# A change to a kernel

A Trainium2 kernel in raw Bass. Each change is traced through the code before it is run; then its result is given, and at the end why.

## The inputs

From the reference program:

~~~python
D_MODEL = 1024
BATCH = 1
SEQ = 1024
DEPTH = 1
ATT_HEADS = 6
ATT_HEAD_DIM = 64
ATT_WIDTH = ATT_HEADS * ATT_HEAD_DIM
IDX_HEADS = 4
IDX_DIM = 64
TOPK_MAX = 256
QBLOCK = 32
POOL_GROUPS = 4
POOL_GROUP_DIM = 64
POOL_WIDTH = POOL_GROUPS * POOL_GROUP_DIM
POOL_WINDOWS = (2, 4, 8, 16)
GLA_HEADS = 4
GLA_DK = 48
GLA_DV = 96
GLA_KEY_WIDTH = GLA_HEADS * GLA_DK
GLA_VAL_WIDTH = GLA_HEADS * GLA_DV
GLA_GATE_RANK = 16
GLA_TAU = 16.0
GLA_CHUNK = 64
MIX_WIDTH = ATT_WIDTH + POOL_WIDTH + GLA_VAL_WIDTH
EPS = 1e-6
IN_SPLITS = (
    ATT_WIDTH, ATT_WIDTH, ATT_WIDTH, ATT_WIDTH,
    IDX_HEADS * IDX_DIM, IDX_DIM, IDX_HEADS,
    POOL_WIDTH, POOL_WIDTH,
    GLA_KEY_WIDTH, GLA_KEY_WIDTH, GLA_VAL_WIDTH,
    GLA_GATE_RANK, GLA_VAL_WIDTH,
)
IN_WIDTH = sum(IN_SPLITS)
kernel_name = "hybrid_dsa_pool_gla_parallel"
_drawn_inputs = setup_inputs
def setup_inputs(seed: int = 0) -> dict:
    key = jax.random.key(seed)
    ks = jax.random.split(key, 12)
    f32 = jnp.float32
    x = jax.random.normal(ks[0], (BATCH, SEQ, D_MODEL), f32)
    norm_g = 1.0 + 0.05 * jax.random.normal(ks[1], (DEPTH, D_MODEL), f32)
    w_in = jax.random.normal(ks[2], (DEPTH, D_MODEL, IN_WIDTH), f32) * D_MODEL ** -0.5
    att_q_gain = 1.0 + 0.05 * jax.random.normal(ks[3], (DEPTH, ATT_HEAD_DIM), f32)
    att_k_gain = 1.0 + 0.05 * jax.random.normal(ks[4], (DEPTH, ATT_HEAD_DIM), f32)
    pool_w = jax.random.normal(ks[5], (DEPTH, POOL_GROUPS, POOL_GROUP_DIM, POOL_GROUP_DIM), f32) * POOL_GROUP_DIM ** -0.5
    pool_scale = 1.0 + 0.1 * jax.random.normal(ks[6], (DEPTH, POOL_WIDTH), f32)
    gla_w_gate = jax.random.normal(ks[7], (DEPTH, GLA_GATE_RANK, GLA_KEY_WIDTH), f32) * GLA_GATE_RANK ** -0.5
    gla_b_gate = 0.1 * jax.random.normal(ks[8], (DEPTH, GLA_KEY_WIDTH), f32)
    gla_out_gain = 1.0 + 0.05 * jax.random.normal(ks[9], (DEPTH, GLA_DV), f32)
    w_out = jax.random.normal(ks[10], (DEPTH, MIX_WIDTH, D_MODEL), f32) * MIX_WIDTH ** -0.5
    return {"x": x, "norm_g": norm_g, "w_in": w_in, "att_q_gain": att_q_gain,
            "att_k_gain": att_k_gain, "pool_w": pool_w, "pool_scale": pool_scale,
            "gla_w_gate": gla_w_gate, "gla_b_gate": gla_b_gate,
            "gla_out_gain": gla_out_gain, "w_out": w_out}
def setup_inputs(seed=0):
    import zlib
    import numpy as np
    out = dict(_drawn_inputs(seed))
    spreads = {}
    factors = {'att_q_gain': 8.0,
     'att_k_gain': 8.0,
     'gla_b_gate': 3.658,
     'gla_out_gain': 3.138,
     'pool_scale': 3.318}
    for name, (base, spread) in spreads.items():
        noise = np.random.default_rng([zlib.crc32(name.encode()), seed]).standard_normal(out[name].shape)
        drawn = base * np.exp(spread * noise) if base else spread * noise
        out[name] = __import__('jax').numpy.asarray(drawn.astype(out[name].dtype))
    for name, factor in factors.items():
        out[name] = (out[name] * factor).astype(out[name].dtype)
    return out
~~~

## The kernel

This version passes the check below. Parts that the changes do not touch are left out, as marked.

~~~python
from contextlib import ExitStack
import numpy as np
import concourse.bass as bass
from concourse import mybir
F32 = mybir.dt.float32
F32R = mybir.dt.float32r
BF16 = mybir.dt.bfloat16
U32 = mybir.dt.uint32
I32 = mybir.dt.int32
U8 = mybir.dt.uint8
ALU = mybir.AluOpType
ACT = mybir.ActivationFunctionType
AX = mybir.AxisListType
P = 128
S = 1024
D = 1024
T = S // P
K = D // P
EPS = 1e-6
HEADS, HD = 6, 64
PAIRS = HEADS // 2
IH, IDIM = 4, 64
TOPK = 256
T0 = TOPK // P
TS = T - T0
GH, GK, GV, RANK = 4, 48, 96, 16
GP = 64
TAU = 16.0
CH = 64
WB = 384
NEG = -3.0e38
NEGM = -1.0e30
IDXW = IH * IDIM + IDIM + IH + RANK
C0 = IDXW
CW = 3 * WB
A0 = C0 + CW
AW = 4 * WB
B0 = A0 + AW
BW = 512
WCOLS = B0 + 2 * WB
BLOCK_AT = [0] + [C0 + WB * i for i in range(3)] + [A0 + WB * i for i in range(6)]
BLOCK_W = [IDXW] + [WB] * 8 + [BW - WB]
NBLK = len(BLOCK_W)
NC_UNITS = 3 * T
MOFF = [P * t * (t + 1) // 2 for t in range(T + 1)]
SOFF = [MOFF[t] - MOFF[T0] for t in range(T + 1)]
PADL = 16
CI, CC, CTI, CTS, CON, CCH, CNT, CW1 = 0, 128, 256, 384, 512, 640, 642, 674
CONSTS = 676
class Chain:
    def __init__(self, engine, sem, after_loop_wait=None):
        self.engine, self.sem, self.n, self.off = engine, sem, 0, 0
        self.after_loop_wait = after_loop_wait
    def step(self, ins):
        ins.then_inc(self.sem, 1)
        self.n += 1
    def wait(self):
        self.engine.wait_ge(self.sem, self.off + self.n)
        if self.after_loop_wait and not isinstance(self.off, int):
            self.after_loop_wait(self.engine)
    def link(self, ins):
        self.step(ins)
        self.wait()
    def loop(self, i, stride):
        self.off, self.began, self.stride = i * stride, self.n, stride
    def end(self, rounds):
        assert self.n - self.began == self.stride, (self.n - self.began, self.stride)
        self.off = 0
        self.n += self.stride * (rounds - 1)
def program(nc, d):
    ctx = ExitStack()
    with ctx:
        def sb(name, shape, dt=F32):
            return ctx.enter_context(nc.sbuf_tensor(name, shape, dt))
        def sem(name):
            return ctx.enter_context(nc.semaphore(name))
# ... lines 77 to 91 left out
        neghalf = sb("neghalf", [P, 32])
        qgain = sb("qgain", [P, HD])
        kgain = sb("kgain", [P, HD])
        gain_o = sb("gain_o", [P, GV])
        wg = sb("wg", [RANK + 1, GH * GK])
# ... lines 97 to 109 left out
        nmx = sb("nmx", [P, 3])
        rsum = sb("rsum", [P, PAIRS, T, 2])
        rinv = sb("rinv", [P, PAIRS, T, 2])
        ssq = sb("ssq", [P, 32])
        rqk = sb("rqk", [P, 32])
        kib = 1024
        placed = {}
        def place(items):
            with ExitStack() as layer:
                at = 0
                for name, shape, dt, first in sorted(items, key=lambda x: x[3]):
                    assert first >= at, (name, first, at)
                    if first > at:
                        layer.enter_context(nc.sbuf_tensor(f"gap_{name}", [P, first - at], U8))
                    placed[name] = layer.enter_context(nc.sbuf_tensor(name, shape, dt))
                    size = int(np.prod(shape[1:])) * {F32: 4, F32R: 4, BF16: 2, U8: 1}[dt]
                    at = first + (size + 31) // 32 * 32
                    placed.setdefault("top", 0)
                    placed["top"] = max(placed["top"], at)
        SC, RL, EV, GL = 124 * kib, 141 * kib, 150 * kib, 156 * kib
# ... lines 130 to 153 left out
        place([("wo_hi", [P, K, 512], F32R, 0), ("wo_lo", [P, K, 512], F32R, 16 * kib),
               ("wo_raw", [P, 4, 512], F32, 32 * kib), ("mixA", [P, PAIRS, S], F32, 40 * kib),
               ("kT", [P, 2, 2, S], F32R, 56 * kib), ("v", [P, T, PAIRS * P], F32, 72 * kib),
               ("qT", [P, 2, S], F32R, 88 * kib), ("prob", [P, 3, S], F32, 96 * kib),
               ("oT_a", [P, S], F32, 108 * kib), ("gate", [P, T, PAIRS * P], F32, 112 * kib),
               ("mix_raw", [P, K - PAIRS, S], F32, 124 * kib), ("oT_b", [P, S], F32, 144 * kib),
               ("probT", [P, 2, T, P], F32, 148 * kib),
               ("raw_qk", [P, 2, T, P], F32, GL), ("sq", [P, 2, T, P], F32, GL + 8 * kib),
# ... lines 162 to 170 left out
        xT_raw, x_sum, x_sq, uT, zT, win, rdiag, rstdB, wpd = (
            v_[n] for n in ("xT_raw", "x_sum", "x_sq", "uT", "zT", "win", "rdiag", "rstdB", "wpd"))
        (wo_hi, wo_lo, wo_raw, mixA, qT, kT, prob, probT, v, gate, raw_qk, sq, qk_st, mix_hi, mix_lo, res,
         outb, mix_raw, wo_hi2, wo_lo2) = (v_[n] for n in (
             "wo_hi", "wo_lo", "wo_raw", "mixA", "qT", "kT", "prob", "probT", "v", "gate", "raw_qk", "sq",
             "qk_st", "mix_hi", "mix_lo", "res", "outb", "mix_raw", "wo_hi2", "wo_lo2"))
        oT = [v_["oT_a"], v_["oT_b"]]
        relu_flat = relus[:, :, :].rearrange("p a n -> p (a n)")
        seen = relu_flat.bitcast(U8)
        whole = ctx.enter_context(nc.sbuf_tensor("region", [P, v_["top"]], U8))
        del whole
        pA = ctx.enter_context(nc.psum_tensor("pA", [P, 2, 512], F32))
        pB = ctx.enter_context(nc.psum_tensor("pB", [P, 2, 512], F32))
        p4, p5, p6, p7 = (ctx.enter_context(nc.psum_tensor(f"p{i}", [P, 512], F32)) for i in range(4, 8))
        bank = [pA[:, 0, :], pA[:, 1, :], pB[:, 0, :], pB[:, 1, :], p4[:, :], p5[:, :], p6[:, :], p7[:, :]]
        proj_c = nc.dram_tensor("proj_c", [S, CW], F32).ap()
        proj_a = nc.dram_tensor("proj_a", [S, AW], F32).ap()
        pool_d = nc.dram_tensor("pool_d", [2, P, S], F32).ap()
        gla_d = nc.dram_tensor("gla_d", [3, P, P + S], F32).ap()
        const_in = sem("const_in")
        xT_in = [sem(f"xT_in{i}") for i in range(4)]
        w_in = [sem(f"w_in{k}") for k in range(K)]
        hT_ready, w_ready = sem("hT_ready"), sem("w_ready")
        x_squared, last_added, x_summed, ss_made, ms_ready, rstd_ready = (
            sem(n) for n in ("x_squared", "last_added", "x_summed", "ss_made", "ms_ready", "rstd_ready"))
        idx_made, idx_staged, idx_turned, idx_kept = (
            sem("idx_made"), sem("idx_staged"), sem("idx_turned"), sem("idx_kept"))
        dots_made, dots_relu, dots_added = sem("dots_made"), sem("dots_relu"), sem("dots_added")
        proj_made, proj_kept = sem("proj_made"), sem("proj_kept")
        spilled = [sem(f"spilled{i}") for i in range(4)]
        mask_ready = sem("mask_ready")
        dve_done, act_done, pool_done = sem("dve_done"), sem("act_done"), sem("pool_done")
        gin_in = [sem(f"gin_in{i}") for i in range(2)]
        ggs_ready = sem("ggs_ready")
        ggT_made, z_made, sums_made, qkT_made, att_made, o_made, y_turned = (
            sem(n) for n in ("ggT_made", "z_made", "sums_made", "qkT_made", "att_made", "o_made", "y_turned"))
        ggT_kept, sp_kept, exps_kept, qkT_kept, att_kept, o_kept, y_kept = (
            sem(n) for n in ("ggT_kept", "sp_kept", "exps_kept", "qkT_kept", "att_kept", "o_kept", "y_kept"))
        nl_done, scaled_done, state_done, masked_done, y_done = (
            sem(n) for n in ("nl_done", "scaled_done", "state_done", "masked_done", "y_done"))
        kv_kept, y_out, gla_clear = sem("kv_kept"), sem("y_out"), sem("gla_clear")
        rdiag_ready, rstdB_made, rstdB_ready = sem("rdiag_ready"), sem("rstdB_made"), sem("rstdB_ready")
        wpd_clear, wpd_in = sem("wpd_clear"), sem("wpd_in")
        pf_made, pf_kept, silu_done = sem("pf_made"), sem("pf_kept"), sem("silu_done")
        pooled_done, yb_made, yb_done, yb_out = sem("pooled_done"), sem("yb_made"), sem("yb_done"), sem("yb_out")
        qk_in, v_in, z_in = sem("qk_in"), sem("v_in"), sem("z_in")
        qk_squared, qk_summed, qk_split = sem("qk_squared"), sem("qk_summed"), sem("qk_split")
        qk_normed = sem("qk_normed")
        turned, kept_act, kept_dve, swapped = sem("turned"), sem("kept_act"), sem("kept_dve"), [sem(f"swapped{i}") for i in range(2)]
        logits_made, logits_read, max_ready, prob_done = (
            sem(n) for n in ("logits_made", "logits_read", "max_ready", "prob_done"))
        pv_made, pv_kept, gate_silu, gate_done, mixA_done = (
            sem(n) for n in ("pv_made", "pv_kept", "gate_silu", "gate_done", "mixA_done"))
        passed = sem("passed")
        wo_in = [sem(f"wo_in{i}") for i in range(4)]
        wo_ready = sem("wo_ready")
        mix_in = sem("mix_in")
        mixhi_ready, mixlo_ready, out_made, out_added = (
            sem("mixhi_ready"), sem("mixlo_ready"), sem("out_made"), sem("out_added"))
        res_in = [sem(f"res_in{i}") for i in range(4)]
        out_out = [sem(f"out_out{i}") for i in range(4)]
        block = ctx.enter_context(nc.Block())
        SMALL = 8 * 16
        NU = NC_UNITS + 4 * T
        NDOT = TS * IH
        NBK = NU // 4 * 16
        OUT_ORDER = [3, 4, 5, 6, 7, 0, 1, 2]
        OUT_TILES = [0, 1, 2, 3, 6, 4, 5, 7]
        BEFORE_TURN = [(0, 0), (0, 2), (2, 4), (4, 6), (6, 8), (8, 8), (8, 8), (8, 8)]
        YB_BANK = [1, 3, 6, 7]
        def flat(ap):
            return ap.rearrange("p a n -> p (a n)")
        def tiles(t0, n=1):
            return slice(t0 * P, (t0 + n) * P)
        def idx_kept_after(t):
            return t + 1 if t < T0 else T0 + 2 * (t + 1 - T0)
        def groups(t):
            return [range(a, min(a + 4, t + 1)) for a in range(0, t + 1, 4)]
        STEPS = HEADS * T
        QK_ROUND = 12
        head_group, prob_group, gate_group, plan = {}, {}, {}, []
        group_no = 0
        for i in range(-1, STEPS + 4):
            todo = []
            if i == -1:
                todo += [("head", (0, n)) for n in range(4)]
            elif i // T + 1 < HEADS and 3 <= i % T < 7:
                todo.append(("head", (i // T + 1, i % T - 3)))
            if i > 3 and (i - 3) % (2 * T) == 0:
                todo += [("gate", ((i - 3) // (2 * T) - 1, n)) for n in range(2)]
            if 2 <= i < STEPS + 2:
                todo += [("prob", (i - 2, tuple(grp))) for grp in groups((i - 2) % T)]
            for kind, what in todo:
                {"head": head_group, "prob": prob_group, "gate": gate_group}[kind][what] = group_no + todo.index((kind, what))
            plan.append([(group_no + n, kind, what) for n, (kind, what) in enumerate(todo)])
            group_no += len(todo)
        by_act = [False] * group_no
        for todo in plan:
            for no, kind, what in todo:
                by_act[no] = kind != "gate" and no % 3 == 1
        def wait_kept(engine, no):
            engine.wait_ge(kept_act if by_act[no] else kept_dve, sum(a == by_act[no] for a in by_act[:no + 1]))
        def group_bank(no):
            return bank[(4, 5, 7)[no % 3]]
        def last_prob_group(s):
            return max(no for (step, _), no in prob_group.items() if step == s)
        def alone(engine):
            engine.sem_inc(passed, 1)
        @block.sync
        def _(sp):
            def load_w(n_at, width, k):
                return sp.dma_start(w_raw[:, k, 0:width], d["w"][k * P:(k + 1) * P, n_at:n_at + width])
            sp.dma_start(norm_g[:, :], d["norm_g"]).then_inc(const_in, 16)
            for k in range(K):
                if k >= 4:
                    sp.wait_ge(hT_ready, k - 3)
                    sp.wait_ge(x_squared, k - 3)
                sp.dma_start(xT_raw[:, k % 4, :], d["xT"][k * P:(k + 1) * P, :]).then_inc(xT_in[k % 4], 16)
                load_w(0, BLOCK_W[0], k).then_inc(w_in[k], 16)
            for name, dst in (("const", const[:, :]), ("qgain", qgain[:, :]), ("kgain", kgain[:, :]),
                              ("gain_o", gain_o[:, :]), ("pscale", pscale[:, :]),
                              ("w_gate", wg[0:RANK, :]), ("b_gate", wg[RANK:RANK + 1, :])):
                sp.dma_start(dst, d[name]).then_inc(const_in, 16)
            for t in range(T):
                sp.wait_ge(w_ready, t + 1)
                load_w(BLOCK_AT[1], WB, t).then_inc(w_in[t], 16)
            for k in range(K):
                sp.wait_ge(w_ready, K + k + 1)
                load_w(BLOCK_AT[2], WB, k).then_inc(w_in[k], 16)
            for n in range(1, 4):
                for t in range(T):
                    u = (n - 1) * T + t
                    sp.wait_ge(proj_kept, u + 1)
                    sp.dma_start(proj_c[tiles(t), (n - 1) * WB:n * WB], evac[:, u % 4, :]).then_inc(spilled[u % 4], 16)
                    sp.wait_ge(w_ready, K * (n + 1) + t + 1)
                    load_w(BLOCK_AT[n + 2], WB, t).then_inc(w_in[t], 16)
            for i in range(4):
# ... lines 308 to 333 left out
            for grp in range(4):
                o = HD * (grp % 2)
                sp.dma_start(wpd[o:o + HD, grp // 2, o:o + HD], d["pool_w"][grp]).then_inc(wpd_in, 16)
            def load_qk(p):
                for w in range(2):
                    sp.dma_start(raw_qk[:, w, :, :], proj_a[:, w * WB + p * P:w * WB + p * P + P].rearrange("(t p) n -> p t n", p=P)).then_inc(qk_in, 16)
            sp.wait_ge(w_ready, NBLK * K)
            sp.dma_start(gate[:, :, :], proj_a[:, 3 * WB:4 * WB].rearrange("(t p) n -> p t n", p=P)).then_inc(z_in, 16)
            sp.wait_ge(qk_normed, 1)
            load_qk(1)
            def load_wo(n):
                k, half = n % K, n // K
                if n >= 4:
                    sp.wait_ge(wo_ready, n - 3)
                sp.dma_start(wo_raw[:, n % 4, :], d["w_out"][OUT_ORDER[k] * P:(OUT_ORDER[k] + 1) * P,
                                                            512 * half:512 * half + 512]).then_inc(wo_in[n % 4], 16)
            def swap(h):
                for half in range(2):
                    wait_kept(sp, head_group[h, 1 + 2 * half])
                    cols = slice(512 * half, 512 * half + 512)
                    for a, b in ((0, HD), (HD, 0)):
                        sp.dma_start(kT[a:a + HD, h % 2, 1, cols].bitcast(F32), kT[b:b + HD, h % 2, 0, cols].bitcast(F32)).then_inc(swapped[half], 16)
            swap(0)
            sp.wait_ge(pf_made, 8)
# ... lines 358 to 363 left out
            swap(1)
            sp.wait_ge(qk_normed, 2)
            load_qk(2)
            for n in range(4, 8):
                load_wo(n)
            for h in range(2, HEADS):
                swap(h)
                if h == 2:
                    sp.wait_ge(yb_out, 4 * 16)
                    sp.wait_ge(y_out, (T + 2) * 16)
                    for n in range(K - PAIRS):
                        sp.dma_start(mix_raw[:, n, :], pool_d[n] if n < 2 else gla_d[n - 2, :, P:]).then_inc(mix_in, 16)
                if h == 3:
# ... lines 377 to 381 left out
            def out_at(u):
                return (tiles(OUT_TILES[u]), slice(0, 512)) if u < T else (tiles(u - T), slice(512, 1024))
# ... lines 384 to 393 left out
        def _(pe):
            def project(out, t, buf, width, first_k=0, last_k=K, ready=None):
                for k in range(first_k, last_k):
                    if ready is not None:
                        pe.wait_ge(w_ready, ready + k + 1)
                    for n, (a, w) in enumerate(((hT_hi, w_hi), (hT_hi, w_lo), (hT_lo, w_hi))):
                        last = nc.tensor.matmul(out, a[:, k, tiles(t)], w[:, buf, k, 0:width],
                                                start=(k == 0 and n == 0), stop=(k == K - 1 and n == 2))
                return last
            passes = ((hT_hi, w_hi), (hT_hi, w_lo), (hT_lo, w_hi))
# ... lines 404 to 419 left out
            def piece(n):
                t, k = T - 2 + n // K, n % K
                last = project(bank[t][:, 0:IDXW], t, 0, IDXW, k, k + 1)
                if k == K - 1:
                    last.then_inc(idx_made, 1)
# ... lines 425 to 446 left out
            def dots(n):
                t, h = T0 + n // IH, n % IH
                width = (t + 1) * P
                if n >= 2:
                    pe.wait_ge(dots_relu, n - 1)
                dst = (pA, pB)[n % 2]
                for c in range(0, width, 512):
                    w = min(512, width - c)
                    for m in range(2):
                        last = nc.tensor.matmul(dst[:, c // 512, 0:w], iqT[:, h, (t - T0) * P:(t - T0 + 1) * P],
                                                ikT[:, m, c:c + w], start=(m == 0), stop=(m == 1))
                last.then_inc(dots_made, 1)
            for n in range(1, 4):
                for t in range(T):
                    u = (n - 1) * T + t
                    if n == 1 and t < TS:
                        for h in range(IH):
                            dots(t * IH + h)
                    if u >= 2:
                        pe.wait_ge(proj_kept, u - 1)
                    project(bank[4 + u % 2][:, 0:WB], t, n % 2, WB, ready=n * K if t == 0 else None).then_inc(proj_made, 1)
            pe.wait_ge(dots_relu, NDOT)
            pe.wait_ge(gla_clear, 1)
# ... lines 470 to 534 left out
            with pe.Fori(0, 2) as it:
                for b in range(2):
                    for t in range(T):
                        pe.wait_ge(proj_kept, it * 16 + (NC_UNITS + 8 * b + t - 1))
                        project(bank[4 + t % 2][:, 0:WB], t, b, WB, ready=it * 16 + K * (4 + b) if t == 0 else None).then_inc(proj_made, 1)
                        if t == 0:
                            gla(7, it * 4 + (2 * b - 1), 1, None)
# ... lines 542 to 547 left out
            for u in range(8):
# ... lines 549 to 570 left out
                last.then_inc(pf_made, 1)
            def turn(no, kind, what):
                if no >= 3:
                    wait_kept(pe, no - 3)
                if kind == "head":
                    (h, n), w = what, what[1] % 2
# ... lines 577 to 579 left out
                elif kind == "prob":
                    sources = [prob[:, what[0] % 3, kt * P:(kt + 1) * P] for kt in what[1]]
                    pe.wait_ge(prob_done, what[0] + 1)
                else:
                    p, n = what
                    sources = [gate[:, 4 * n + i, p * P:(p + 1) * P] for i in range(4)]
                    pe.wait_ge(gate_done, p + 1)
                for n, src in enumerate(sources):
                    last = nc.tensor.transpose(group_bank(no)[:, n * P:(n + 1) * P], src, ident)
# ... lines 589 to 639 left out
            def out(t, k, w_hi_, w_lo_):
                for n, (a, w) in enumerate(((mix_hi, w_hi_), (mix_hi, w_lo_), (mix_lo, w_hi_))):
                    last = nc.tensor.matmul(bank[t], a[:, k, tiles(t)], w[:, k, :],
                                            start=(k == 0 and n == 0), stop=(k == K - 1 and n == 2))
                return last
            for k in range(K):
# ... lines 646 to 648 left out
                for t in OUT_TILES:
# ... lines 650 to 655 left out
                    if k == 0 and t in (4, 5, 7):
                        for no in range(group_no - 3, group_no):
                            if (4, 5, 7)[no % 3] == t:
                                wait_kept(pe, no)
                    last = out(t, k, wo_hi, wo_lo)
                    if k == K - 1:
# ... lines 662 to 670 left out
        def _(act):
# ... lines 672 to 685 left out
            def relu(n):
                t = T0 + n // IH
                act.wait_ge(dots_made, n + 1)
                if n >= 2:
                    act.wait_ge(dots_added, n - 1)
                src = flat((pA, pB)[n % 2][:, :, :])
                nc.scalar.activation(relus[:, n % 2, 0:(t + 1) * P], src[:, 0:(t + 1) * P], ACT.Relu).then_inc(dots_relu, 1)
            def keep(u_off, u, t, func, spills):
                act.wait_ge(proj_made, u_off + (u + 1))
                if spills is not None:
                    act.wait_ge(spilled[u % 4], spills)
                nc.scalar.activation(evac[:, u % 4, :], bank[4 + u % 2][:, 0:WB], func,
                                     scale=rstd[:, t:t + 1]).then_inc(proj_kept, 1)
# ... lines 699 to 706 left out
            def turn_in(i, tile_at):
                nc.scalar.activation(ggs[:, :], gg[:, bass.ds(tile_at, 1), :].rearrange("p a n -> p (a n)"), ACT.Copy).then_inc(ggs_ready, 1)
# ... lines 709 to 780 left out
            def squares(p):
                act.wait_ge(qk_in, p * 32 + 32)
                for w in range(2):
                    last = nc.scalar.activation(flat(sq[:, w, :, :]), flat(raw_qk[:, w, :, :]), ACT.Square)
                last.then_inc(qk_squared, 1)
            def mix_high(k):
                c = OUT_ORDER[k]
                if c >= PAIRS:
                    act.wait_ge(mix_in, 16 * (K - PAIRS))
                if k == 1:
                    act.wait_ge(pv_made, STEPS)
                if c < PAIRS:
                    act.wait_ge(mixA_done, c + 1)
                src = mix_raw[:, k, :] if c >= PAIRS else mixA[:, c, :]
                nc.scalar.activation(mix_hi[:, k, :], src, ACT.Copy).then_inc(mixhi_ready, 1)
            squares(0)
            gla(7, T - 1, 1)
            for u in range(4, 8):
# ... lines 799 to 801 left out
                if u == 4:
                    act.wait_ge(qk_split, 2)
                    squares(1)
            def keep_groups(i):
                for no, kind, what in plan[i + 1]:
                    if by_act[no]:
                        act.wait_ge(turned, no + 1)
                        if kind == "head":
                            (h, n) = what
                            dst = (kT[:, h % 2, 0, :] if n % 2 else qT[:, h % 2, :])[:, 512 * (n // 2):512 * (n // 2) + 512]
                        else:
                            s, grp = what
                            dst = flat(probT[:, s % 2, grp[0]:grp[-1] + 1, :])
                            if s >= 2:
                                act.wait_ge(pv_made, s - 1)
                        nc.scalar.activation(dst, group_bank(no)[:, 0:dst.shape[-1]], ACT.Copy).then_inc(kept_act, 1)
            keep_groups(-1)
            act.wait_ge(z_in, 16)
            nc.scalar.activation(flat(gate[:, :, :]), flat(gate[:, :, :]), ACT.Silu).then_inc(gate_silu, 1)
            for i in range(STEPS + 4):
                if i >= 4:
# ... lines 823 to 825 left out
                    if h >= 4:
                        act.wait_ge(mixA_done, h // 2 - 1)
                    rows = slice(HD * (h % 2), HD * (h % 2) + HD)
                    nc.scalar.activation(oT[(h // 2) % 2][rows, tiles(t)], bank[6][rows, 0:P], ACT.Copy).then_inc(pv_kept, 1)
                if i < STEPS + 3:
                    keep_groups(i)
                if i < STEPS:
                    h, t = i // T, i % T
                    act.wait_ge(max_ready, i + 1)
                    nc.scalar.activation(prob[:, i % 3, 0:(t + 1) * P], prob[:, i % 3, 0:(t + 1) * P], ACT.Exp,
                                         bias=nmx[:, i % 3:i % 3 + 1], accum_out=rsum[:, h // 2, t, h % 2:h % 2 + 1]).then_inc(prob_done, 1)
                if i == QK_ROUND:
# ... lines 838 to 844 left out
        def _(dve):
# ... lines 846 to 849 left out
            for k in range(K):
                dve.wait_ge(xT_in[k % 4], 16 * (k // 4 + 1))
                link(vec.tensor_scalar(hT_hi[:, k, :], xT_raw[:, k % 4, :], norm_g[:, k:k + 1], None, ALU.mult))
                vec.scalar_tensor_tensor(out=hT_lo[:, k, :], in0=xT_raw[:, k % 4, :], scalar=norm_g[:, k:k + 1],
                                         in1=hT_hi[:, k, :].bitcast(F32), op0=ALU.mult, op1=ALU.subtract).then_inc(hT_ready, 1)
# ... lines 855 to 861 left out
            vec.tensor_scalar(rtmp[:, 0:T], bank[T - 1][:, 0:T], 1.0 / D, EPS, ALU.mult, ALU.add).then_inc(ms_ready, 1)
            dve.sem_inc(y_done, 2)
            dve.wait_ge(rstd_ready, 1)
            def stage_high(t):
                dve.wait_ge(idx_made, t + 1)
                if t >= 2:
                    dve.wait_ge(idx_turned, t - 1)
                own.step(vec.tensor_scalar(stage[:, t % 2, 0:5, 0:IDIM].bitcast(F32R), bank[t][:, 0:5 * IDIM].rearrange("p (h n) -> p h n", h=5),
                                           rstd[:, t:t + 1], None, ALU.mult))
            stage_high(0)
            for t in range(T):
# ... lines 873 to 876 left out
                own.step(vec.scalar_tensor_tensor(out=st[:, 0:5, IDIM:P], in0=src, scalar=r, in1=st[:, 0:5, 0:IDIM],
                                                  op0=ALU.mult, op1=ALU.subtract))
                vec.tensor_scalar(gg[:, t, :], bank[t][:, IDXW - RANK:IDXW], r, None, ALU.mult)
                vec.tensor_scalar(iw[:, t, :], bank[t][:, 5 * IDIM:5 * IDIM + IH], r, IH ** -0.5, ALU.mult, ALU.mult)
                vec.tensor_copy(st[:, 5, IDIM:P], st[:, 4, 0:IDIM])
# ... lines 882 to 885 left out
            for n in range(NDOT):
# ... lines 887 to 890 left out
                if h == 0:
                    vec.tensor_scalar(sc, relus[:, n % 2, 0:(t + 1) * P], wgt, None, ALU.mult).then_inc(dots_added, 1)
                else:
                    dve.wait_ge(dots_added, n)
# ... lines 895 to 901 left out
            def count(thresholds, op, dst):
                link(count_tiles(thresholds, op, dst, T0, T))
            def count_tiles(thresholds, op, dst, first, end):
                for t in range(first, end):
                    at = thresholds if isinstance(thresholds, float) else thresholds[:, t - T0:t - T0 + 1]
                    last = vec.tensor_scalar(out=seen[:, SOFF[t]:SOFF[t + 1]], in0=scores[:, SOFF[t]:SOFF[t + 1]], scalar1=at,
                                             scalar2=None, op0=op, op1=ALU.add, accum_out=dst[:, t - T0:t - T0 + 1])
                return last
            own.step(vec.memset(bits[:, 0, :], 1 << 30))
            count(0.0, ALU.is_ge, cnt)
            link(vec.tensor_scalar(pat[:, :], cnt[:, :], float(TOPK), None, ALU.is_lt))
            link(vec.tensor_scalar(pat[:, :].bitcast(I32), pat[:, :].bitcast(I32), 31, 31, ALU.arith_shift_left, ALU.arith_shift_right))
            link(vec.tensor_tensor(cand[:, :], pat[:, :], bits[:, 0, :], ALU.bitwise_xor))
            def try_bit(n):
                bit, below = bits[:, n, :], bits[:, 1 - n, :]
                own.step(vec.tensor_scalar(below, bit, 1, None, ALU.logical_shift_right))
                count_tiles(cand[:, :].bitcast(F32), ALU.is_ge, cnt, T0, T - 2)
                own.wait()
                vec.tensor_tensor(ahead[:, :], cand[:, :], below, ALU.bitwise_xor)
                link(count_tiles(cand[:, :].bitcast(F32), ALU.is_ge, cnt, T - 2, T))
                link(vec.scalar_tensor_tensor(out=undo[:, :], in0=cnt[:, :], scalar=float(TOPK), in1=bit, op0=ALU.is_lt, op1=ALU.mult))
                link(vec.tensor_tensor(cand[:, :], ahead[:, :], undo[:, :], ALU.bitwise_xor))
# ... lines 924 to 932 left out
            for t in range(T0, T):
                sc, m = scores[:, SOFF[t]:SOFF[t + 1]], mask[:, MOFF[t]:MOFF[t + 1]]
                width, at = (t + 1) * P, slice(t - T0, t - T0 + 1)
                eq, upto = relus[:, 0, 0:width], relus[:, 1, 0:width]
                link(vec.tensor_scalar(eq, sc, thr[:, at], None, ALU.is_equal))
                link(vec.tensor_tensor_scan(out=upto, data0=eq, data1=eq, initial=0.0, op0=ALU.add, op1=ALU.max))
                link(vec.scalar_tensor_tensor(out=eq, in0=upto, scalar=need[:, at], in1=eq, op0=ALU.is_le, op1=ALU.mult))
# ... lines 940 to 944 left out
            for t in range(T):
                last = vec.tensor_scalar(rdiag[:, t, :], ident, rstd[:, t:t + 1], None, ALU.mult)
            link(last)
            dve.sem_inc(rdiag_ready, 1)
            vec.memset(uT[:, :, 0:PADL], 0.0)
            dve.wait_ge(rstdB_made, 1)
            link(vec.memset(win[:, :, 0:PADL], 0.0))
            dve.wait_ge(rstdB_ready, 1)
            def keep(u):
                dve.wait_ge(pf_made, u + 1)
                m, half = u // 2, u % 2
                cols = slice(512 * half, 512 * half + 512)
                dst = uT[:, m, PADL + 512 * half:PADL + 512 * half + 512] if m < 2 else zT[:, m - 2, cols]
                vec.tensor_tensor(dst, bank[4 + u % 2], rstdB[:, cols], ALU.mult).then_inc(pf_kept, 1)
            def add_shifted(dst, src, shift, rows):
                link(vec.tensor_tensor(dst[rows, shift:PADL + S], src[rows, shift:PADL + S], src[rows, 0:PADL + S - shift], ALU.add))
            def pool(m):
                dve.wait_ge(pf_kept, 2 * m + 2)
                a, b, u_ = win[:, 0, :], win[:, 1, :], uT[:, m, :]
                both, low, high = slice(0, P), slice(0, HD), slice(HD, P)
                add_shifted(a, u_, 1, both)
                if m == 0:
# ... lines 967 to 971 left out
                for r, w in ((low, a), (high, b)):
                    head, rest = slice(PADL, 2 * PADL), slice(2 * PADL, PADL + S)
                    link(vec.tensor_tensor(w[r, head], w[r, head], pool_cnt[r, m, :], ALU.mult))
                    own.step(vec.tensor_tensor(u_[r, head], w[r, head], u_[r, head], ALU.subtract))
                    link(vec.scalar_tensor_tensor(out=u_[r, rest], in0=w[r, rest], scalar=pool_w1[r, m:m + 1], in1=u_[r, rest],
                                                  op0=ALU.mult, op1=ALU.subtract))
                dve.sem_inc(pooled_done, 1)
            def sums(p):
                dve.wait_ge(qk_squared, p + 1)
                vec.tensor_reduce(ssq[:, :], sq[:, :, :, :].rearrange("p w t (h n) -> p (w t h) n", h=2), axis=AX.X,
                                  op=ALU.add).then_inc(qk_summed, 1)
# ... lines 983 to 990 left out
            for u in range(6, 8):
                keep(u)
            def keep_groups(i):
                for no, kind, what in plan[i + 1]:
                    if by_act[no]:
                        continue
                    dve.wait_ge(turned, no + 1)
                    if kind == "gate":
                        p, n = what
                        cols = slice(512 * n, 512 * n + 512)
                        dve.wait_ge(pv_kept, (p + 1) * 2 * T)
                        vec.tensor_tensor(mixA[:, p, cols], group_bank(no), oT[p % 2][:, cols], ALU.mult).then_inc(kept_dve, 1)
                        if n == 1:
                            wait_kept(dve, no)
                            dve.sem_inc(mixA_done, 1)
                        continue
                    if kind == "head":
                        (h, n) = what
                        dst = (kT[:, h % 2, 0, :] if n % 2 else qT[:, h % 2, :])[:, 512 * (n // 2):512 * (n // 2) + 512]
                    else:
                        s, grp = what
                        dst = flat(probT[:, s % 2, grp[0]:grp[-1] + 1, :])
                        if s >= 2:
                            dve.wait_ge(pv_made, s - 1)
                    vec.tensor_copy(dst, group_bank(no)[:, 0:dst.shape[-1]]).then_inc(kept_dve, 1)
            keep_groups(-1)
            sums(1)
            for u in range(4):
                m, half = u // 2, u % 2
                dve.wait_ge(yb_made, u + 1)
                dve.wait_ge(silu_done, u + 1)
                z = zT[:, m, 512 * half:512 * half + 512]
                vec.scalar_tensor_tensor(out=z, in0=bank[YB_BANK[u]], scalar=pscale[:, m:m + 1], in1=z, op0=ALU.mult, op1=ALU.mult).then_inc(yb_done, 1)
            def mix_low(k):
                c = OUT_ORDER[k]
                dve.wait_ge(mixhi_ready, k + 1)
                src = mix_raw[:, k, :] if c >= PAIRS else mixA[:, c, :]
                vec.tensor_tensor(mix_lo[:, k, :], src, mix_hi[:, k, :].bitcast(F32), ALU.subtract).then_inc(mixlo_ready, 1)
            g_all = gate[:, :, :].rearrange("p t (h n) -> p t h n", n=HD)
            for i in range(STEPS + 4):
                if i < STEPS:
                    t = i % T
                    width = (t + 1) * P
                    dve.wait_ge(logits_made, i + 1)
                    if i >= 3:
                        dve.wait_ge(turned, last_prob_group(i - 3) + 1)
                    vec.tensor_tensor_reduce(out=prob[:, i % 3, 0:width], in0=flat((pA, pB)[i % 2][:, :, :])[:, 0:width],
                                             in1=mask[:, MOFF[t]:MOFF[t + 1]], scale=1.0, scalar=NEG, op0=ALU.add, op1=ALU.max,
                                             accum_out=mx[:, i % 3:i % 3 + 1]).then_inc(logits_read, 1)
                    dve.wait_ge(logits_read, i + 1)
                    vec.tensor_scalar(nmx[:, i % 3:i % 3 + 1], mx[:, i % 3:i % 3 + 1], -1.0, None, ALU.mult).then_inc(max_ready, 1)
                if i % (2 * T) == 1 and i > 1:
                    p = i // (2 * T) - 1
                    dve.wait_ge(prob_done, (p + 1) * 2 * T)
                    link(vec.reciprocal(flat(rinv[:, p, :, :]), flat(rsum[:, p, :, :])))
                    dve.wait_ge(gate_silu, 1)
                    g = g_all[:, :, 2 * p:2 * p + 2, :]
                    vec.tensor_tensor(g, g, rinv[:, p, :, :, None].broadcast_to([P, T, 2, HD]), ALU.mult).then_inc(gate_done, 1)
                keep_groups(i)
                if i == QK_ROUND + 1:
                    sums(2)
                if i == STEPS - 3:
                    mix_low(0)
            for k in range(1, K):
                mix_low(k)
            for u in range(2 * T):
                dve.wait_ge(out_made, u + 1)
                dve.wait_ge(res_in[u % 4], 16 * (u // 4 + 1))
                if u >= 4:
                    dve.wait_ge(out_out[u % 4], 16 * (u // 4))
                vec.tensor_tensor(outb[:, u % 4, :], bank[OUT_TILES[u] if u < T else u - T], res[:, u % 4, :], ALU.add).then_inc(out_added, 1)
        @block.gpsimd
        def _(pool):
            own = Chain(pool, pool_done, alone)
            link = own.link
            gp = nc.gpsimd
            def split_w(buf, k, width, arrived):
                pool.wait_ge(w_in[k], arrived)
                if not isinstance(arrived, int):
                    alone(pool)
                link(gp.tensor_scalar(w_hi[:, buf, k, 0:width], w_raw[:, k, 0:width], 1.0, 1.0, ALU.mult, ALU.mult))
                gp.tensor_tensor(w_lo[:, buf, k, 0:width], w_raw[:, k, 0:width], w_hi[:, buf, k, 0:width].bitcast(F32),
                                 ALU.subtract).then_inc(w_ready, 1)
            own.step(gp.memset(neghalf[:, :], -0.5))
            for n in range(5):
                if n == 1:
                    pool.wait_ge(x_squared, K)
                    gp.tensor_tensor(x_sum[:, 1, :], x_sq[:, K - 2, :], x_sq[:, K - 1, :], ALU.add).then_inc(last_added, 1)
                    pool.wait_ge(ms_ready, 1)
# ... lines 1080 to 1091 left out
            link(gp.memset(ggT[:, :], 1.0))
            pool.sem_inc(gla_clear, 1)
            def gla(stage_no, i, j, rounds):
                if stage_no == 2:
# ... lines 1096 to 1106 left out
                if stage_no == 4:
# ... lines 1108 to 1112 left out
                    for c in range(2):
# ... lines 1114 to 1118 left out
                        own.wait()
                    pool.sem_inc(state_done, 1)
                if stage_no == 5:
                    pool.wait_ge(att_kept, i + 1)
# ... lines 1123 to 1125 left out
                if stage_no == 6:
# ... lines 1127 to 1129 left out
                    link(gp.tensor_tensor(grs[:, :], grs[:, :], neghalf[:, 0:GH], ALU.pow))
                    link(gp.tensor_tensor(osb[:, j, :, :], osb[:, j, :, :], grs[:, :, None].broadcast_to([P, GH, GV]), ALU.mult))
                    link(gp.tensor_tensor(osb[:, j, :, :], osb[:, j, :, :], gain_o[:, None, :].broadcast_to([P, GH, GV]), ALU.mult))
                    z = gin[:, j, 2 * WB:3 * WB]
                    gp.tensor_tensor(flat(osb[:, j, :, :]), flat(osb[:, j, :, :]), z, ALU.mult).then_inc(y_done, 1)
            with pool.Fori(0, 2) as it:
                own.loop(it, 2 * (K + 1 + 2 * 6 + 2 * 4))
                for b in range(2):
                    pool.wait_ge(proj_made, it * 16 + T * (3 + b))
                    for t in range(T):
# ... lines 1140 to 1142 left out
                        if t < 7:
                            gla(t + 1, it * 4 + 2 * b, 0, it * 2 + b)
                        if t > 0 and t not in (3, 5):
                            gla(t, it * 4 + (2 * b + 1), 1, it * 2 + b)
                own.end(2)
            for i in range(4):
                pool.wait_ge(spilled[i], NBK)
            link(gp.memset(wpd[:, :, :], 0.0))
            pool.sem_inc(wpd_clear, 1)
            pool.wait_ge(proj_made, T * 7)
            for k in range(K):
                split_w(1, k, BLOCK_W[9], 16 * 10)
            def norm_qk(p):
                pool.wait_ge(qk_in, p * 32 + 32)
                pool.wait_ge(qk_summed, p + 1)
                link(gp.tensor_scalar(rtmp[:, :], ssq[:, :], 1.0 / HD, EPS, ALU.mult, ALU.add))
                link(gp.tensor_tensor(rqk[:, :], rtmp[:, :], neghalf[:, :], ALU.pow))
                link(gp.tensor_scalar(rqk[:, 0:2 * T], rqk[:, 0:2 * T], HD ** -0.5, 1.0, ALU.mult, ALU.mult))
                for w in range(2):
                    raw = raw_qk[:, w, :, :].rearrange("p t (h n) -> p (t h) n", h=2)
                    nrm = sq[:, w, :, :].rearrange("p t (h n) -> p (t h) n", h=2)
                    link(gp.tensor_tensor(nrm, raw, rqk[:, 2 * T * w:2 * T * w + 2 * T, None].broadcast_to([P, 2 * T, HD]), ALU.mult))
                    own.step(gp.tensor_tensor(nrm, nrm, (qgain, kgain)[w][:, None, :].broadcast_to([P, 2 * T, HD]), ALU.mult))
                own.wait()
                pool.sem_inc(qk_normed, 1)
            def split_qk(h):
                if h == 0:
                    pool.wait_ge(y_turned, T + 1)
                if h >= 2:
                    pool.wait_ge(turned, head_group[h - 2, 3] + 1)
                for w in range(2):
                    st = qk_st[:, w, h % 2, :, :]
                    src = sq[:, w, :, HD * (h % 2):HD * (h % 2) + HD]
                    link(gp.tensor_scalar(st[:, :, 0:HD].bitcast(F32R), src, 1.0, 1.0, ALU.mult, ALU.mult))
                    last = gp.tensor_tensor(st[:, :, HD:P], src, st[:, :, 0:HD], ALU.subtract)
                last.then_inc(qk_split, 1)
            def split_wo(n, hi, lo):
                pool.wait_ge(wo_in[n % 4], 16 * (n // 4 + 1))
                k = n % K
                link(gp.tensor_scalar(hi[:, k, :], wo_raw[:, n % 4, :], 1.0, 1.0, ALU.mult, ALU.mult))
                gp.tensor_tensor(lo[:, k, :], wo_raw[:, n % 4, :], hi[:, k, :].bitcast(F32), ALU.subtract).then_inc(wo_ready, 1)
            norm_qk(0)
            split_qk(0)
            split_qk(1)
            norm_qk(1)
            split_qk(2)
            split_qk(3)
            for n in range(4):
                split_wo(n, wo_hi, wo_lo)
            norm_qk(2)
            split_qk(4)
            for n in range(4, K):
                split_wo(n, wo_hi, wo_lo)
            split_qk(5)
            pool.wait_ge(turned, head_group[HEADS - 1, 3] + 1)
            for n in range(K, 2 * K):
                split_wo(n, wo_hi2, wo_lo2)
def kernel(x, norm_g, w_in, att_q_gain, att_k_gain, pool_w, pool_scale, gla_w_gate, gla_b_gate,
           gla_out_gain, w_out):
    import concourse.bacc as bacc
    from concourse.bass_utils import run_bass_kernel_spmd as run
    def cols(a, b):
        return np.asarray(w_in)[0][:, a:b]
    def rows(a, n):
        return np.ascontiguousarray(np.broadcast_to(np.asarray(a).reshape(1, n), (P, n)))
    at = np.cumsum([0, 384, 384, 384, 384, 256, 64, 4, 256, 256, 192, 192, 384, 16, 384])
    aq, _, _, _, iq, _, iw, pu, _, gq, _, gv, gg, gz, end = at
    w = np.concatenate([cols(iq, pu), cols(gg, gz), cols(gq, gg), cols(gz, end), cols(aq, iq), cols(pu, gq),
                        np.zeros((D, WCOLS - B0 - BW), np.float32)], axis=1)
    j, i = np.arange(P)[:, None], np.arange(P)[None, :]
    same = (j // CH) == (i // CH)
    tok = np.arange(PADL)
    wins = [(2, 4), (8, 16)]
    cnt_ = np.zeros((P, 2, PADL), np.float32)
    w1 = np.zeros((P, 2), np.float32)
    for m in range(2):
        for g in range(2):
            cnt_[HD * g:HD * g + HD, m] = (1.0 / np.minimum(tok + 1, wins[m][g])).astype(np.float32)
            w1[HD * g:HD * g + HD, m] = 1.0 / wins[m][g]
    const = np.concatenate([
        np.eye(P), np.where(i <= j, 0.0, NEG), (j <= i) & same, (j > i) & same, np.ones((P, P)),
        j // CH == np.arange(2)[None, :], cnt_.reshape(P, 2 * PADL), w1], axis=1).astype(np.float32)
    assert const.shape == (P, CONSTS)
    x0 = np.ascontiguousarray(np.asarray(x)[0])
    arrays = {
        "x": x0, "xT": np.ascontiguousarray(x0.T),
        "norm_g": np.ascontiguousarray(np.asarray(norm_g)[0].reshape(K, P).T),
        "w": np.ascontiguousarray(w), "const": const,
        "qgain": rows(att_q_gain, HD), "kgain": rows(att_k_gain, HD), "gain_o": rows(gla_out_gain, GV),
        "pscale": np.ascontiguousarray(np.asarray(pool_scale)[0].reshape(2, P).T),
        "w_gate": np.ascontiguousarray(np.asarray(gla_w_gate)[0]),
# ... lines 1234 to 1238 left out
    d = {n: nc.dram_tensor(f"in_{n}", a.shape, F32, kind="ExternalInput").ap() for n, a in arrays.items()}
    d["out"] = nc.dram_tensor("out_dram", (S, D), F32, kind="ExternalOutput").ap()
# ... lines 1241 to 1244 left out
~~~

## The check

Each version is built for the chip and then run in the instruction-level simulator with its race detector on. The run must end, and the outputs must be finite and agree with the reference within bounds. A version can fail by a data race, a semaphore race, a deadlock, NaN or inf, wrong values, a read of memory that it has not written, or a refusal by the build. The simulator fills memory that was never written with NaN and refuses most reads of bytes that still belong to an earlier tile.

## Change 1, to the kernel above

~~~diff
--- before.py
+++ after.py
@@ -215,7 +215,7 @@
         pooled_done, yb_made, yb_done, yb_out = sem("pooled_done"), sem("yb_made"), sem("yb_done"), sem("yb_out")
         qk_in, v_in, z_in = sem("qk_in"), sem("v_in"), sem("z_in")
         qk_squared, qk_summed, qk_split = sem("qk_squared"), sem("qk_summed"), sem("qk_split")
-        qk_normed = sem("qk_normed")
+        qk_normed, sums_inverted = sem("qk_normed"), sem("sums_inverted")
         turned, kept_act, kept_dve, swapped = sem("turned"), sem("kept_act"), sem("kept_dve"), [sem(f"swapped{i}") for i in range(2)]
         logits_made, logits_read, max_ready, prob_done = (
             sem(n) for n in ("logits_made", "logits_read", "max_ready", "prob_done"))
@@ -267,13 +267,16 @@
         by_act = [False] * group_no
         for todo in plan:
             for no, kind, what in todo:
-                by_act[no] = kind != "gate" and no % 3 == 1
+                by_act[no] = kind == "prob" and what[1][0] == 0 or kind == "head" and what[1] % 2 == 1
         def wait_kept(engine, no):
             engine.wait_ge(kept_act if by_act[no] else kept_dve, sum(a == by_act[no] for a in by_act[:no + 1]))
         def group_bank(no):
             return bank[(4, 5, 7)[no % 3]]
         def last_prob_group(s):
             return max(no for (step, _), no in prob_group.items() if step == s)
+        def times_gate(ops, p):
+            g = gate[:, :, p * P:(p + 1) * P].rearrange("p t (h n) -> p t h n", h=2)
+            ops.tensor_tensor(g, g, rinv[:, p, :, :, None].broadcast_to([P, T, 2, HD]), ALU.mult).then_inc(gate_done, 1)
         def alone(engine):
             engine.sem_inc(passed, 1)
         @block.sync
@@ -1026,7 +1029,6 @@
                 dve.wait_ge(mixhi_ready, k + 1)
                 src = mix_raw[:, k, :] if c >= PAIRS else mixA[:, c, :]
                 vec.tensor_tensor(mix_lo[:, k, :], src, mix_hi[:, k, :].bitcast(F32), ALU.subtract).then_inc(mixlo_ready, 1)
-            g_all = gate[:, :, :].rearrange("p t (h n) -> p t h n", n=HD)
             for i in range(STEPS + 4):
                 if i < STEPS:
                     t = i % T
@@ -1043,10 +1045,9 @@
                     p = i // (2 * T) - 1
                     dve.wait_ge(prob_done, (p + 1) * 2 * T)
                     link(vec.reciprocal(flat(rinv[:, p, :, :]), flat(rsum[:, p, :, :])))
-                    dve.wait_ge(gate_silu, 1)
-                    g = g_all[:, :, 2 * p:2 * p + 2, :]
-                    vec.tensor_tensor(g, g, rinv[:, p, :, :, None].broadcast_to([P, T, 2, HD]), ALU.mult).then_inc(gate_done, 1)
-                keep_groups(i)
+                    dve.sem_inc(sums_inverted, 1)
+                    if p == PAIRS - 1:
+                        times_gate(vec, p)
                 if i == QK_ROUND + 1:
                     sums(2)
                 if i == STEPS - 3:
@@ -1181,6 +1182,10 @@
                 k = n % K
                 link(gp.tensor_scalar(hi[:, k, :], wo_raw[:, n % 4, :], 1.0, 1.0, ALU.mult, ALU.mult))
                 gp.tensor_tensor(lo[:, k, :], wo_raw[:, n % 4, :], hi[:, k, :].bitcast(F32), ALU.subtract).then_inc(wo_ready, 1)
+            def gate_of(p):
+                pool.wait_ge(gate_silu, 1)
+                pool.wait_ge(sums_inverted, p + 1)
+                times_gate(gp, p)
             norm_qk(0)
             split_qk(0)
             split_qk(1)
@@ -1190,10 +1195,12 @@
             for n in range(4):
                 split_wo(n, wo_hi, wo_lo)
             norm_qk(2)
+            gate_of(0)
             split_qk(4)
             for n in range(4, K):
                 split_wo(n, wo_hi, wo_lo)
             split_qk(5)
+            gate_of(1)
             pool.wait_ge(turned, head_group[HEADS - 1, 3] + 1)
             for n in range(K, 2 * K):
                 split_wo(n, wo_hi2, wo_lo2)
~~~

### Trace

1. The diff, hunk by hunk.
 - Hunk 1: a new semaphore `sums_inverted` beside `qk_normed`.
 - Hunk 2: `by_act` changes from `no % 3 == 1` (non-gate) to "prob group starting at tile 0, or odd head group". New helper `times_gate(ops, p)` works on `gate` and `rinv`, and increments `gate_done`.
 - Hunk 3: the name `g_all` is dropped from the Vector block.
 - Hunk 4: in the Vector loop over `i`, four lines go: the wait on `gate_silu`, the view `g`, the multiply, and `keep_groups(i)`. Three lines come: `dve.sem_inc(sums_inverted, 1)` and a `times_gate(vec, p)` for `p == PAIRS - 1`.
 - Hunk 5: `gate_of(p)` on GpSimd, waiting on `gate_silu` and `sums_inverted`.
 - Hunk 6: calls `gate_of(0)` after `norm_qk(2)` and `gate_of(1)` after `split_qk(5)`.

2. Hunk 1 with hunks 4 and 5. `sums_inverted` is incremented only by Vector, after `link(vec.reciprocal(...))`, whose `own` wait precedes the increment. So `pool.wait_ge(sums_inverted, p + 1)` sees a finished `rinv[:, p]`. `rinv` is [P, 3, 8, 2], and `rinv[:, p, :, :, None]` broadcast to [P, 8, 2, 64] matches the view of `gate[:, :, p*128:(p+1)*128]`, also [P, 8, 2, 64]. All operands are SBUF, which GpSimd may read; it may not touch PSUM, and none is PSUM here.

3. Hunk 2, numbering by hand. The plan for i = -1 holds heads (0,0) to (0,3), numbers 0 to 3. Rounds 0 and 1 are empty: `3 <= i % T` is false and prob needs `2 <= i`. Round 2 holds prob step 0, number 4. Round 3: `i // T + 1 = 1 < 6` and `3 % 8 = 3`, so head (1,0) is number 5, then prob step 1 is number 6. Round 4: head (1,1) is 7, prob step 2 is 8. Round 5: head (1,2) is 9, prob step 3 is 10.

4. New owners. Heads 0 and 2: False (Vector). Heads 1 and 3: True (Scalar). Number 4: True. Number 5, head (1,0): `0 % 2 == 1` is false, so Vector. 6, 7 and 8: True. 9, head (1,2): Vector. Later, prob groups starting at tile 4 (steps with t >= 4) and every gate group also belong to Vector. The Python precedence `and` before `or` gives what the line seems to mean.

5. Is the bank recycling still tied to the right engine? `turn(no)` waits `wait_kept(pe, no - 3)`, which selects the semaphore by `by_act[no - 3]` and counts entries of the same owner up to it. Number 3 into bank 4 waits for 0: `kept_dve >= 1`. Number 4 into bank 5 waits for 1: `kept_act >= 1`. Number 5 into bank 7 waits for 2: `kept_dve >= 2`. Number 6 waits for 3: `kept_act >= 2`. The counting adapts by itself; `swap(h)` uses the same function on head groups 1 and 3, both Scalar. The selection is sound provided each owner actually keeps its groups.

6. Does each owner keep its groups? On Scalar, `keep_groups(-1)` and, in its loop, `if i < STEPS + 3: keep_groups(i)` stand unchanged. On Vector, `keep_groups(-1)` stands before `sums(1)`. The loop's call is the last removed line of hunk 4: `-                keep_groups(i)`. Could it be re-added in another hunk? The hunk's header is 10 old lines to 9 new: six of context, four removed, three added. The next hunk shifts from 1181 to 1182, which agrees with the running offset of +1, so no line between them changed. The printed loop afterwards holds the logits work, the reciprocal, `sums(2)` and `mix_low(0)`, with no keep.

7. Vector's increments of `kept_dve` are all inside its `keep_groups`: the gate branch and the `tensor_copy`. Scalar increments only `kept_act`, and GpSimd increments neither. With only round -1 executed, Vector keeps numbers 0 and 2, so `kept_dve` stops at 2.

8. Following it forward. Numbers 3 to 7 are transposable as far as banks go: 7 waits for 4, which is `kept_act >= 3`, met by Scalar in round 2. Number 8 (prob step 2, bank 7) runs `wait_kept(pe, 5)`: False entries up to 5 are 0, 2 and 5, so the wait is `kept_dve >= 3`. The value stays 2. TensorE stops here. The body of `turn` is partly left out, but this wait is printed at its head.

9. Who else stops? Scalar in round 4 needs `turned >= 9` for number 8, owned by it. Vector at i = 5 waits `turned >= last_prob_group(2) + 1 = 9`, or stops earlier on `logits_made`. No other printed path raises `kept_dve`. GpSimd reaches `gate_of(0)` at the latest: it needs `sums_inverted >= 1`, raised at i = 17, which Vector never reaches. SyncE would also stop in its chain, since the output needs TensorE and Vector. The wait in step 8 is circular: nothing left can raise it.

10. Even without number 8, the gate groups would never be multiplied into `mixA`: `dve.sem_inc(mixA_done, 1)` sits in the same uncalled branch, and Scalar's `mix_high` waits `mixA_done >= c + 1`.

11. Could a race come first? Before the stop, the moved keeps are number 3 (Vector to Scalar) and number 4 (bank 5: already Scalar). Scalar waits `turned >= 4` before reading bank 4, and TensorE's number 6 waits for that read. Number 3 writes `kT[:, 0, 0, 512:1024]`, and `swap(0)` waits for it through `kept_act >= 2`. The Trainium skill warns that two engines on one PSUM bank and quadrant collide, but each bank here passes by these waits. How the logits code waits for `kT` and `qT` is left out, so nothing is concluded from it.

12. The remaining places. `times_gate(vec, 2)` lacks its own `gate_silu` wait, and `gate_done` now has two incrementing engines; both lie at i >= 17 or later, past the stop. `gate_of(1)` before the `turned` wait is likewise never reached in effect.

13. Weighing. The missing Vector keep is certain on every schedule and is met in TensorE's eighth-numbered transpose, before any new gate code runs. The moved head keep closes with `wait_kept`. The forecast is a hang: TensorE waiting for `kept_dve >= 3`, with Scalar and Vector waiting on `turned`.

Verdict before the run: it deadlocks (chance of passing: 2 in 100).

### Result

The version deadlocked.

~~~text
DeadlockException: Deadlock detected!
simulate(): machine quiescent with 17 timeline(s) still parked — deadlock:
  core 0 I-2702: parked on SemWait { wait: SyncWait { sync_type: semaphore, id: 185, ant_name: Some("kept_dve"), wait_mode: sem_ge_imm, wait_value: Some(3), wait_reg: None }, receive_overhead_ns: 12 }
  core 0 I-4677: parked on SemWait { wait: SyncWait { sync_type: semaphore, id: 183, ant_name: Some("turned"), wait_mode: sem_ge_imm, wait_value: Some(9), wait_reg: None }, receive_overhead_ns: 4 }
  core 0 I-5524: parked on SemWait { wait: SyncWait { sync_type: semaphore, id: 188, ant_name: Some("logits_made"), wait_mode: sem_ge_imm, wait_value: Some(6), wait_reg: None }, receive_overhead_ns: 11 }
  core 0 I-600: parked on SemWait { wait: SyncWait { sync_type: semaphore, id: 184, ant_name: Some("kept_act"), wait_mode: sem_ge_imm, wait_value: Some(8), wait_reg: None }, receive_overhead_ns: 0 }
  core 0 I-6526: parked on SemWait { wait: SyncWait { sync_type: semaphore, id: 183, ant_name: Some("turned"), wait_mode: sem_ge_imm, wait_value: Some(12), wait_reg: None }, receive_overhead_ns: 35 }
[cut]
~~~

## Trying a fix

Steps 6 to 9 found it: TensorE's `kept_dve >= 3` is number 8's wait; Scalar holds `turned >= 9`, Vector `logits_made >= 6`, SyncE `kept_act >= 8` (head (1,3)), GpSimd `turned >= 12` in `split_qk(3)`. The message is cut. Vector's loop needs `keep_groups(i)` back.

~~~diff
--- before.py
+++ after.py
@@ -1049,4 +1049,5 @@
                     if p == PAIRS - 1:
                         times_gate(vec, p)
+                keep_groups(i)
                 if i == QK_ROUND + 1:
                     sums(2)
~~~

Vector again keeps number 5 and all later groups it owns, and raises `mixA_done`. New exposure: `gate_of` and the mixed owners now run. `times_gate(vec, 2)` follows `gate_silu` through GpSimd's `gate_done` and the earlier gate keeps; its increment comes after TensorE's wait for 2. GpSimd's waits on rounds 17 and 33 precede the gate turns in 19 and 35. The left-out waits for `probT`, `qT` and `kT` are the main risk. Chance of passing: 88 in 100.

The patched version passed the check.

The run confirms that `keep_groups(i)` was the missing piece and that the forecast's risk, the left-out waits for `probT`, `qT` and `kT`, did not bring a failure; the patched version was not run on a chip. The patch cures the fault. It gives up nothing of the change: the new owners, `gate_of` and `times_gate` stay. Vector's call before the loop is intact, and no other printed place needs mending.

## Why change 1 failed

The rule comes from the code: a `wait_ge` above the total that its semaphore can still reach never passes. The Trainium skill's page on debugging hangs counts an unsatisfiable semaphore wait as a usual cause, so a chip would hang too (not run). Before the change, Scalar and Vector each called `keep_groups` in every round that gave them a group (Scalar skips round 51, which holds only gate groups), so every group that `by_act` gave to either had an engine to copy it and raise its count.

The trace in hindsight. The forecast was right. Steps 6 to 8 decided it.
Step 11 is false: "the moved keeps are number 3 (Vector to Scalar) and number 4". Number 4 was Scalar's already (4 % 3 == 1), as the step's own bracket says; number 6 moved with 3 (6 % 3 == 0), which the step missed.
Step 13 is false in "Scalar and Vector waiting on `turned`": Vector stands on `logits_made`, the alternative step 9 allowed.
Step 9 is false in "circular": no cycle holds `kept_dve` at 2, since the change deleted the only call that could raise it further, whatever the other engines do.
Step 12's missing `gate_silu` wait and twofold `gate_done` increments stand in the patched version, which passed. Vector's last multiply comes after its gate keep of round 35, which follows GpSimd's waits and multiplies through `gate_done` and `turned`.
Steps 8 and 11 named left-out lines without resting on them.

To carry over. When an edit deletes or moves a call, list each semaphore that the call raised, total what can still raise it, and compare with the first wait that asks for more.
